# A change to a kernel

A Trainium2 kernel in Tile. Each change is traced through the code before it is run; then its result is given, and at the end why.

## The inputs

From the reference program:

~~~python
D_MODEL = 1024
BATCH = 1
SEQ = 512
DEPTH = 1
HEAD_DIM = 64
N_HEADS_NSA = 8
N_KV_NSA = 2
GROUP_NSA = N_HEADS_NSA // N_KV_NSA
N_HEADS_FOX = 8
MIX_WIDTH = (N_HEADS_NSA + N_HEADS_FOX) * HEAD_DIM
NSA_Q_W = N_HEADS_NSA * HEAD_DIM
NSA_KV_W = N_KV_NSA * HEAD_DIM
FOX_W = N_HEADS_FOX * HEAD_DIM
PROJ_SIZES = (NSA_Q_W, NSA_KV_W, NSA_KV_W, NSA_KV_W, NSA_KV_W, NSA_KV_W, NSA_KV_W,
              3 * N_HEADS_NSA, FOX_W, FOX_W, FOX_W, N_HEADS_FOX)
IN_WIDTH = sum(PROJ_SIZES)
D_FF = 2816
D_PLE = 256
ROPE_THETA = 500000.0
ROT_DIM = HEAD_DIM // 4
CMP_BLOCK = 32
CMP_STRIDE = 16
CMP_HIDDEN = 256
SEL_BLOCK = 64
SEL_TOPK = 16
WINDOW = 512
NSA_Q_BLOCK = 32
FOX_Q_BLOCK = 128
FORCED_SCORE = 1e6
EPS = 1e-6
NEG = -1e30
N_META = 16
HGRN_HEADS = 8
HGRN_EXPAND = 128
HGRN_FDIM = HGRN_HEADS * HGRN_EXPAND
HGRN_VDIM = D_MODEL
HGRN_HEAD_V = HGRN_VDIM // HGRN_HEADS
CONV_DIM = D_MODEL
CONV_WIDTH = 3
FFN_CONV_WIDTH = 3
CHUNK = 64
IN_TOTAL = sum(IN_SIZES)
def setup_inputs(seed=0):
    out = dict(first_inputs(seed))
    for name, value in second_inputs(seed + 1).items():
        if name != "x":
            out[name + "_2"] = value
    return out
def setup_inputs(seed=0):
    import zlib
    import numpy as np
    out = dict(_drawn_inputs(seed))
    spreads = {}
    factors = {'q_norm_nsa': 2.757,
     'k_norm_cmp': 3.819,
     'k_norm_slc': 5.796,
     'k_norm_win': 6.628,
     'cmp_pos_k': 8.0,
     'cmp_pos_v': 3.469,
     'ffn2_norm': 3.491,
     'ple_gate_norm': 6.872,
     'ple_norm': 2.844,
     'lb_param_2': 8.0,
     'attn_norm_w_2': 4.246,
     'hgrn_norm_w_2': 61.747,
     'ffn_norm_w_2': 26.692,
     'ffn_conv_b_2': 40.075,
     'final_norm_w_2': 7.79}
    for name, (base, spread) in spreads.items():
        noise = np.random.default_rng([zlib.crc32(name.encode()), seed]).standard_normal(out[name].shape)
        drawn = base * np.exp(spread * noise) if base else spread * noise
        out[name] = jnp.asarray(drawn.astype(out[name].dtype))
    for name, factor in factors.items():
        out[name] = (out[name] * factor).astype(out[name].dtype)
    return out
~~~

## The kernel

This version passes the check below. Parts that the changes do not touch are left out, as marked.

~~~python
from contextlib import ExitStack
import numpy as np
import concourse.bass as bass
import concourse.tile as tile
from concourse import mybir
FT = mybir.dt.float32
FR = mybir.dt.float32r
AF = mybir.ActivationFunctionType
OP = mybir.AluOpType
AX = mybir.AxisListType
SEQ, DM, DFF, META = 512, 1024, 2816, 16
T2 = SEQ + META
PRE = 4
CUT = META - PRE
TN = SEQ + PRE
TC = TN + 4
KB = DM // 128
FB = DFF // 128
HB = FB // 2
EPS = 1e-6
BIG = 1e30
LEVELS = (16, 8, 4, 2, 1)
NS, NZ, NPROB = 10, 3, 6
HALF_GROUPS = {"kk": (768, 1024), "qa0": (0, 128), "cc": (512, 640), "qa1": (256, 384), "vf0": (2328, 2456),
               "vf1": (2584, 2712), "kf0": (1816, 1944), "qf0": (1304, 1432), "kf1": (2072, 2200), "qf1": (1560, 1688)}
ATT_ORDER = ["cc", "kk", "qa0", "cmp_k", "qa1", "cmp_v", "kf0", "qf0", "kf1", "qf1", "vf0", "vf1"]
PCOLS = [("ffn1_norm", 8), ("mix_norm", 8), ("ffn2_norm", 8), ("ple_gate_norm", 8), ("ple_norm", 8),
# ... lines 28 to 32 left out
POFF = {}
# ... lines 34 to 37 left out
PW = _o
KCOLS = [("cos", 64), ("sin", 64), ("causal", 512), ("mcmp", 128), ("vcmp", 4), ("sel", 8)]
KOFF = {}
_o = 0
for _n, _w in KCOLS:
    KOFF[_n] = (_o, _w)
    _o += _w
KW = _o
class Clocks:
    ENGINES = ("PE", "DVE", "ACT", "POOL")
    HOP = {("ACT", "ACT"): 143.0, ("ACT", "DVE"): 142.0, ("ACT", "PE"): 270.0, ("DVE", "DVE"): 127.0, ("DVE", "ACT"): 128.0,
           ("DVE", "PE"): 250.0, ("PE", "ACT"): 197.0, ("PE", "DVE"): 196.0, ("PE", "PE"): 0.0}
    SETTLED = 250.0
    def __init__(self):
        self.free = dict.fromkeys(self.ENGINES, 0.0)
        self.hop = {e: np.array([self.HOP.get((f, e), 200.0) for f in self.ENGINES]) for e in self.ENGINES}
        self.marks, self.names, self.counts, self.index = {}, {}, {}, {}
        self.last = self.skip = 0.0
    def now(self):
        return max(self.free["PE"], self.skip)
    def spot(self, ap):
        t = ap.tensor
        step, parts = ap.ap[0]
        if t.name not in self.names:
            n = self.counts[t.tag] = self.counts.get(t.tag, -1) + 1
            self.names[t.name] = key = (t.tag, n % max(t.bufs or 1, 1))
            if key not in self.marks:
                self.marks[key] = np.full((2, len(self.ENGINES), 4, step), -1e9)
        start, o = divmod(ap.offset, step)
        dims = tuple(ap.ap[1:])
        if (o, dims) not in self.index:
            x = np.array([o])
            for s, c in dims:
                x = np.unique((x[:, None] + s * np.arange(c)).ravel())
            self.index[o, dims] = slice(x[0], x[-1] + 1) if len(x) == x[-1] - x[0] + 1 else x
        return self.marks[self.names[t.name]], slice(start // 32, (start + parts - 1) // 32 + 1), self.index[o, dims]
    def written(self, ap):
        m, q, x = self.spot(ap)
        return m[0, :, q, x].max() + self.SETTLED
    def issue(self, eng, cost, reads, writes):
        t = self.free[eng]
        e, hop = self.ENGINES.index(eng), self.hop[eng]
        reads, writes = [self.spot(a) for a in reads], [self.spot(a) for a in writes]
        for m, q, x in reads:
            t = max(t, (m[0][:, q, x].max(axis=(1, 2)) + hop).max())
        for m, q, x in writes:
            t = max(t, (m[:, :, q, x].max(axis=(0, 2, 3)) + hop).max())
        end = self.free[eng] = t + cost
        for k, spots in ((1, reads), (0, writes)):
            for m, q, x in spots:
                m[k, e, q, x] = end
        self.last = max(self.last, end)
def _free_size(ap):
    n = 1
    for c in ap.shape[1:]:
        n *= c
    return n
class Engine:
    def __init__(self, engine, name, clocks):
        self._engine, self._name, self._clocks = engine, name, clocks
    def __getattr__(self, fn):
        f = getattr(self._engine, fn)
        def call(*a, **k):
            r = f(*a, **k)
            if fn != "dma_start":
                self._note(fn, a, k)
            return r
        return call
    def _note(self, fn, a, k):
        if fn == "preload_act_table_set":
            self._clocks.issue(self._name, 1283.0, [], [])
            return
        args = list(a) + [v for n, v in k.items() if n not in ("out", "accum_out")]
        if "out" in k:
            args.insert(0, k["out"])
        aps = [x for x in args if isinstance(x, bass.AP)]
        outs, ins = aps[:1], aps[1:]
        n = max(_free_size(x) for x in aps[:2])
        scalars = sum(_free_size(x) == 1 for x in ins[1:])
        if "accum_out" in k:
            outs = outs + [k["accum_out"]]
        psum = [x.space == bass.MemoryType.PSUM for x in ins[:1] + outs[:1]]
        if self._name == "PE":
            n, m = _free_size(outs[0]), _free_size(ins[0])
            load = m / 1.2
            if fn == "transpose":
                cost = max(n / 1.2, load) + 2
            elif ins[0].dtype == FR:
                cost = max(n / 2.4, load) + 3
            else:
                cost = 2 * max(n / 1.2, load) + 4
        elif self._name == "ACT":
            cost = (51 if psum[0] else 93) + n * 0.833 + 93 * (scalars > 0 or "accum_out" in k)
        elif self._name == "DVE":
            if fn == "memset":
# ... lines 133 to 142 left out
class Slots:
    def __init__(self, clocks, n):
        self.clocks = clocks
        self.free = {i: 0.0 for i in range(n)}
    def ready(self, keep=0):
        now = self.clocks.now()
        return sum(t <= now for t in self.free.values()) > keep
    def get(self, keep=0, low=False):
        now = self.clocks.now()
        if not self.ready(keep):
            return None
        i = min(self.free, key=lambda j: (self.free[j] > now, j) if low else (self.free[j], j))
        del self.free[i]
        return i
    def give(self, i, when=None):
        assert i not in self.free
        self.free[i] = self.clocks.last if when is None else when
class Stream:
    def __init__(self, nc, vector, scalar, pool, specs, raw_bufs=4, ahead=2):
        self.nc, self.vector, self.scalar, self.pool, self.specs = nc, vector, scalar, pool, specs
        self.raw_bufs, self.ahead = raw_bufs, ahead
        self.raw, self.parts, self.kept = {}, {}, {}
        self.nd = self.ns = self.i = self.held = 0
    def load(self):
        ap, split = self.specs[self.nd]
        n = ap.shape[1]
        t = self.pool.tile([128, 1024], FT, name="wraw", tag="wraw", bufs=self.raw_bufs)
        self.nc.sync.dma_start(t[:, :n], ap)
        self.raw[self.nd] = t
        self.nd += 1
    def split(self):
        j = self.ns
        n = self.specs[j][0].shape[1]
        raw = self.raw[j]
        if self.specs[j][1]:
            if j in self.kept:
                hi, lo = (self.kept[j].tile([128, 1024], FR, name=x) for x in ("khi", "klo"))
            else:
                hi, lo = (self.pool.tile([128, 1024], FR, name=x, tag=x, bufs=self.ahead + 1) for x in ("whi", "wlo"))
            self.scalar.activation(hi[:, :n], raw[:, :n], AF.Copy)
            self.vector.tensor_sub(lo[:, :n], raw[:, :n], hi[:, :n].bitcast(FT))
            self.parts[j] = (hi, lo)
            del self.raw[j]
        self.ns += 1
    def keep(self, j, pool):
        self.kept[j] = pool
    def advance(self):
        while self.ns < min(self.i + self.ahead - self.held, len(self.specs)):
            while self.nd <= self.ns:
                self.load()
            self.split()
        low = min(self.raw) if self.raw else self.nd
        while self.nd < len(self.specs) and self.nd - low < self.raw_bufs:
            self.load()
    def get(self):
        while self.ns <= self.i:
            while self.nd <= self.ns:
                self.load()
            self.split()
        j = self.i
        self.i += 1
        if self.specs[j][1]:
            return self.parts.pop(j)
        return self.raw.pop(j)
def build(tc, A, out, dbg=None):
    nc = tc.nc
    M = Clocks()
    V, S, P, G = (Engine(e, n, M) for e, n in ((nc.vector, "DVE"), (nc.scalar, "ACT"), (nc.tensor, "PE"),
                                               (nc.gpsimd, "POOL")))
    ctx = ExitStack()
    base = ctx.enter_context(tc.tile_pool(name="base", bufs=1))
    wp = ctx.enter_context(tc.tile_pool(name="wp", bufs=1))
    ctx.enter_context(tc.manual_schedule())
    specs = []
    def add(ap, split=True):
        specs.append((ap, split))
    def add_down(w):
        def half(hf):
            for fb in range(KB):
                add(w[hf * KB + fb][:, :6 * 128])
                add(w[hf * KB + fb][:, 6 * 128:])
        return half
    def add_ffn(wg, wu, wd):
        half = add_down(wd)
        for hf in range(2):
            for f in range(HB):
                add(wg[hf * HB + f])
                add(wu[hf * HB + f])
            half(hf)
    add_ffn(A["ffn1_wg"], A["ffn1_wu"], A["ffn1_wd"])
    specs[0:1] = [(A["ffn1_wg"][0][:, c:c + 512], True) for c in (0, 512)]
    for a, b in ((0, 3), (3, 6), (6, 8)):
        add(A["w_aux"][:, a * 288:b * 288])
    for what in ATT_ORDER:
# ... lines 237 to 239 left out
        else:
            for c in range(2):
                add(A["w_half"][2 * list(HALF_GROUPS).index(what) + c])
    for half in range(2):
        for i in range(KB):
# ... lines 245 to 251 left out
    def in2_order(cb):
        if cb == 0:
            return "i q f g a gb c x b".split()
        return ("f q" if cb == KB - 1 else "q f").split() + "i g a gb c x b".split()
    for cb in range(KB):
        for name in in2_order(cb):
            add(A["w_in_2"][IN2.index(name) * KB + cb])
    first_out2 = len(specs)
    for i in range(KB):
        add(A["w_out_2"][i])
# ... lines 262 to 267 left out
    h = base.tile([128, KB, T2], FT, name="h")
    X0 = (base.tile([128, KB, T2], FR, name="x0h"), base.tile([128, KB, T2], FR, name="x0l"))
    X1 = (base.tile([128, KB, T2], FR, name="x1h"), base.tile([128, KB, T2], FR, name="x1l"))
    ssq = base.tile([128, T2], FT, name="ssq")
    rB = base.tile([128, T2], FT, name="rB")
    rtok = base.tile([128, 5], FT, name="rtok")
    par = base.tile([128, PW], FT, name="par")
    ident = base.tile([128, 128], FT, name="ident")
    ones = base.tile([128, 128], FT, name="ones")
    onesr = base.tile([128, 128], FR, name="onesr")
    def pc(name, j=0, rows=128):
        o, w = POFF[name]
        return par[:rows, o + j:o + j + 1]
    G.dma_start(ident, A["ident"])
    G.dma_start(h[:, :, :META], A["meta"].rearrange("p (k t) -> p k t", k=KB))
    V.memset(ones, 1.0)
    V.tensor_copy(onesr, ones)
    ws = Stream(nc, V, S, wp, specs)
    class Task:
        def __init__(self, gen, ready):
            self.gen, self.ready, self.cond = gen, ready, None
        def runnable(self, now):
            return self.ready <= now and (self.cond is None or self.cond())
        def advance(self):
            M.last = 0.0
            try:
                self.cond = next(self.gen)
                self.ready = M.last
            except StopIteration:
                tasks.remove(self)
    tasks, slots = [], []
    def spawn(gen, ready=0.0):
        tasks.append(Task(gen, ready))
    def service():
        moved = True
        while moved:
            moved = False
            for t in list(tasks):
                if t in tasks and t.runnable(M.now()):
                    t.advance()
                    moved = True
    def force():
# ... lines 310 to 312 left out
        times += [w + M.SETTLED for w in M.free.values() if w + M.SETTLED > now]
        if not times:
            def line(g):
                while g.gi_yieldfrom is not None and hasattr(g.gi_yieldfrom, "gi_frame"):
                    g = g.gi_yieldfrom
                return g.__name__, g.gi_frame.f_lineno
            raise RuntimeError(f"nothing left to wait for: {[(line(t.gen), t.ready) for t in tasks]} {now}")
        M.skip = min(times)
        service()
    def wait(cond):
        while not cond():
            service()
            if not cond():
                force()
    def drain():
        wait(lambda: not tasks)
    class Handle:
        def __init__(self, store, i, t):
            self.store, self.i, self.t = store, i, t
        def free(self):
            self.store.slots.give(self.i)
    class Store:
        def __init__(self, pool, name, n, shape, dt=FT):
            self.pools = pool if isinstance(pool, list) else [pool] * n
            self.name, self.shape, self.dt = name, shape, dt
            self.slots = Slots(M, n)
            slots.append(self.slots)
        def close(self):
            slots.remove(self.slots)
        def drop(self, ids):
            wait(lambda: all(i in self.slots.free for i in ids))
            for i in ids:
                del self.slots.free[i]
        def get(self, keep=0, low=False):
            i = self.slots.get(keep, low)
            if i is None:
                return None
            n = f"{self.name}{i}"
            return Handle(self, i, self.pools[i].tile(self.shape, self.dt, name=n, tag=n, bufs=1))
        def take(self, keep=0):
            while True:
                x = self.get(keep)
                if x is not None:
                    return x
                yield lambda: self.slots.ready(keep)
        def grab(self, low=False):
            wait(self.slots.ready)
            return self.get(0, low)
    sets = {"now": None}
    def table(want):
        if sets["now"] != want:
            S.preload_act_table_set(want)
            sets["now"] = want
    def act(o, i, fn, exact=False, **kw):
        want = {AF.Exp: "natural_log_exp_and_others", AF.Ln: "natural_log_exp_and_others",
                AF.Silu: "silu_and_others", AF.Sigmoid: "sigmoid_and_others"}.get(fn)
        if fn == AF.Ln and exact:
            want = "natural_log"
        if want:
            table(want)
        return S.activation(o, i, fn, **kw)
    def mm3(ps, w, x, first, last):
        (hi, lo), (x_hi, x_lo) = w, x
        for n, (a, b) in enumerate(((hi, x_hi), (hi, x_lo), (lo, x_hi))):
            for p, c in ps:
                P.matmul(p, a, b[:, c], start=first and n == 0, stop=last and n == 2)
    def wk(w, k, n=128):
        return w[0][:, k * n:(k + 1) * n], w[1][:, k * n:(k + 1) * n]
    def run(pieces, ev=None):
        for i, p in enumerate(pieces):
            p()
            if i == len(pieces) // 2:
                ws.advance()
            service()
        if ev is not None:
            spawn(ev, M.free["PE"])
            service()
    def pieces_of(ps, w, x, ks=range(KB), first=0, last=KB - 1, step=1, off=0):
        ks = list(ks)
        def xs(k):
            return x[k] if isinstance(x, list) else (x[0][:, k], x[1][:, k])
        def piece(part):
            def f():
                for k in part:
                    mm3(ps, wk(w, k - off), xs(k), k == first, k == last)
            return f
        return [piece(ks[i:i + step]) for i in range(0, len(ks), step)]
    def refine(r, v, t, wide=None):
        V.scalar_tensor_tensor(t, r, -0.5, r, op0=OP.mult, op1=OP.mult)
        V.tensor_mul(t, t, v)
        if wide is None:
            V.scalar_tensor_tensor(r, t, 1.5, r, op0=OP.add, op1=OP.mult)
        else:
            o, shape = wide
            V.scalar_tensor_tensor(o, t[..., None].to_broadcast(shape), 1.5, r[..., None].to_broadcast(shape),
                                   op0=OP.add, op1=OP.mult)
    def rsqrt(r, v, t, wide=None):
        yield
        act(r, v, AF.Ln)
        act(r, r, AF.Exp, scale=-0.5)
        yield
        refine(r, v, t, wide)
    class Norm:
        def __init__(self, gain, c0, n, x, pool):
            self.gain, self.c0, self.n, self.x, self.pool = gain, c0, n, x, pool
            self.count = 0
        def prep(self, kb):
            self.parts(kb)
            yield
            self.square(kb)
        def parts(self, kb):
            c = slice(self.c0, self.c0 + self.n)
            if self.x is not None:
                xh, xl = (t[:, kb, :self.n] for t in self.x)
                S.activation(xh, h[:, kb, c], AF.Copy, scale=pc(self.gain, kb))
                V.scalar_tensor_tensor(xl, h[:, kb, c], pc(self.gain, kb), xh.bitcast(FT), op0=OP.mult,
                                       op1=OP.subtract)
        def square(self, kb):
            c = slice(self.c0, self.c0 + self.n)
            if self.count == 0:
                S.activation(ssq[:, :self.n], h[:, kb, c], AF.Square)
            else:
                sq = self.pool.tile([128, T2], FT, name="sq", tag="sq", bufs=2)
                S.activation(sq[:, :self.n], h[:, kb, c], AF.Square)
                V.tensor_add(ssq[:, :self.n], ssq[:, :self.n], sq[:, :self.n])
            self.count += 1
        def factors(self, banks, pool):
            yield lambda: self.count == KB and M.written(ssq[:, :self.n]) <= M.now()
            yield from wide_factors(ssq, self.n, rB, banks, pool)
        def token_factors(self, banks, **k):
            yield lambda: self.count == KB and M.written(ssq[:, :self.n]) <= M.now()
            yield from row_factors(ssq, self.n, rtok, banks, **k)
    def tok_blocks(n):
        if n == SEQ:
            return [(j, j * 128, 128) for j in range(4)]
        return [(4, 0, META)] + [(j, META + j * 128, 128) for j in range(4)]
    def wide_factors(src, n, dst, banks, pool):
        hi = pool.tile([128, T2], FR, name="nhi")[:, :n]
        lo = pool.tile([128, T2], FR, name="nlo")[:, :n]
        v = pool.tile([128, T2], FT, name="nwv")[:, :n]
        t = pool.tile([128, T2], FT, name="nwt")[:, :n]
        dst = dst[:, :n]
        S.activation(hi, src[:, :n], AF.Copy)
        yield
        V.tensor_sub(lo, src[:, :n], hi.bitcast(FT))
        yield
        for c in ([slice(0, n)] if n <= 512 else [slice(0, n // 2), slice(n // 2, n)]):
            b = yield from banks.take()
            d = b.t[:, :c.stop - c.start]
            for i, x in enumerate((hi, lo)):
                P.matmul(d, onesr, x[:, c], start=i == 0, stop=i == 1)
            yield
# ... lines 465 to 467 left out
    def row_factors(src, n, r, banks, dst=None, keep_v=None):
# ... lines 469 to 474 left out
        v = base.tile([128, 8], FT, name="nv", tag="nv", bufs=2)
        t = base.tile([128, 8], FT, name="nt", tag="nt", bufs=2)
        v, t, r = v[:, :nj], t[:, :nj], r[:, :nj]
        V.tensor_scalar(v, ps[:, :nj], 1.0 / DM, EPS, op0=OP.mult, op1=OP.add)
        if keep_v is not None:
            V.tensor_scalar(keep_v, v, EPS, None, op0=OP.mult)
        b.free()
# ... lines 482 to 493 left out
    def down_proj(hid, evac, accs):
        for fb in range(KB):
            b = accs.grab()
            ps = [(b.t, c512)]
            run(pieces_of(ps, ws.get(), hid, range(0, 6), 0, HB - 1))
            run(pieces_of(ps, ws.get(), hid, range(6, HB), 0, HB - 1, off=6), evac(fb, b))
    def ffn(norm, next_norm, pool, extra=None):
        n = SEQ
        hh = pool.tile([128, HB, n], FR, name="hh")
        hl = pool.tile([128, HB, n], FR, name="hl")
        def glu(f, g_, u_):
            yield lambda: state["rB"]
            g = pool.tile([128, n], FT, name="g", bufs=2)
            u = pool.tile([128, n], FT, name="u", bufs=2)
# ... lines 508 to 519 left out
        def evac(hf):
            def one(fb, b):
                hs = h[:, fb, META:]
                V.scalar_tensor_tensor(hs, b.t, 0.5, hs, op0=OP.mult, op1=OP.add)
                b.free()
                if hf:
                    yield
                    yield from next_norm.prep(fb)
                yield
            return one
        state = {"rB": False}
        def factors():
            yield from norm.factors(banks, pool)
            state["rB"] = True
        def up(b):
            if ws.i < 2:
                run(pieces_of([(b.t, c512)], ws.get(), norm.x, range(4)))
                return pieces_of([(b.t, c512)], ws.get(), norm.x, range(4, 8), off=4)
            return pieces_of([(b.t, c512)], ws.get(), norm.x)
        spawn(factors())
        for hf in range(2):
            for f in range(HB):
# ... lines 542 to 544 left out
                run(up(u_), glu(f, g_, u_))
                if extra is not None and hf == 0 and f == 5:
                    extra()
            down_proj((hh, hl), evac(hf), banks)
    c512 = slice(0, SEQ)
    PS = bass.MemoryType.PSUM
    ps_a, ps_b = ctx.enter_context(ExitStack()), ctx.enter_context(ExitStack())
    pa_ = ps_a.enter_context(tc.tile_pool(name="psa", bufs=1, space=PS, side="right"))
    pb_ = ps_b.enter_context(tc.tile_pool(name="psb", bufs=1, space=PS, side="left"))
    banks = Store([pa_] * 4 + [pb_] * 4, "b", 8, [128, 512])
    with tc.tile_pool(name="ffn1", bufs=1) as pool:
# ... lines 556 to 563 left out
        for kb in range(KB):
            n0.parts(kb)
            if kb in (0, 1, 4):
                ws.split()
# ... lines 568 to 573 left out
    with tc.tile_pool(name="att", bufs=1) as pool:
        kc = pool.tile([128, KW], FT, name="kconst")
        G.dma_start(kc, A["kconst"])
        def kk(name):
            o, w = KOFF[name]
            return kc[:, o:o + w]
        selr = pool.tile([40, 8], FR, name="selr")
        CC = pool.tile([40, SEQ], FR, name="CC")
        VF = pool.tile([128, 4, 8, 65], FT, name="VF")
        VS = pool.tile([128, 4, 4, 65], FT, name="VS")
        GF = pool.tile([128, 4, 32], FT, name="GF")
        G3 = pool.tile([128, 4, 24], FT, name="G3")
        G0V = pool.tile([128, 4, 8], FT, name="G0V")
        OA = pool.tile([128, 4, 512], FT, name="OA")
        OB = pool.tile([128, 4, 512], FT, name="OB")
        cols = pool.tile([128, 4], FT, name="cols")
        tabs = pool.tile([128, 3, 2, 4, 16], FT, name="tabs")
        e2 = pool.tile([128, 4], FT, name="e2")
        KC = pool.tile([128, 2, 2, 32], FR, name="KC")
        VBD = pool.tile([64, 2, 128], FT, name="VBD")
        w2 = pool.tile([128, 2, 2, 64], FT, name="w2")
# ... lines 595 to 609 left out
        def seen(*aps):
            return lambda: all(M.written(a) <= M.now() for a in aps)
# ... lines 612 to 657 left out
        def proj_aux():
            bs = [banks.grab() for _ in range(4)]
            k = 0
            for nk in (3, 3, 2):
                w = ws.get()
                def piece(k, i, w=w):
                    def f():
                        hi, lo = wk(w, i, 288)
                        for t in range(4):
                            c = slice(t * 128, (t + 1) * 128)
                            for n, (a, b) in enumerate(((X0[0], hi), (X0[0], lo), (X0[1], hi))):
                                P.matmul(bs[t].t[:, :288], a[:, k, c], b, start=k == 0 and n == 0,
                                         stop=k == KB - 1 and n == 2)
                    return f
# ... lines 672 to 689 left out
        def ev_vf(bs, half):
            yield lambda: done["rB"]
            for t in range(4):
                src = bs[t // 2].t[:, (t % 2) * 256:(t % 2) * 256 + 256].rearrange("p (a d) -> p a d", a=4)
                S.activation(VF[:, t, 4 * half:4 * half + 4, 0:64], src, AF.Copy, scale=rtok[:, t:t + 1])
                if t % 2:
                    bs[t // 2].free()
                yield
            done["vf", half] = True
        def proj_half(ev):
            bs = [banks.grab() for _ in range(2)]
            for wi in range(2):
                w = ws.get()
                def piece(k, i, w=w):
                    def f():
                        hi, lo = wk(w, i, 256)
                        for t in range(4):
                            c = slice(t * 128, (t + 1) * 128)
                            d = bs[t // 2].t[:, (t % 2) * 256:(t % 2) * 256 + 256]
                            for n, (a, b) in enumerate(((X0[0], hi), (X0[0], lo), (X0[1], hi))):
                                P.matmul(d, a[:, k, c], b, start=k == 0 and n == 0 and t % 2 == 0,
                                         stop=k == KB - 1 and n == 2, skip_group_check=True)
                    return f
                run([piece(4 * wi + i, i) for i in range(4)], ev(bs) if wi else None)
        def halves(a):
            return slice(64 * a, 64 * a + 64), slice(64 - 64 * a, 128 - 64 * a)
        def stack(n, keep=0):
            while not stacks.ready(n + keep - 1):
                yield lambda: stacks.ready(n + keep - 1)
            r = [stacks.get() for _ in range(n)]
            return [(i, stack_tiles[i]) for i in r]
        def split_q(z, col, r):
            for a in range(2):
                me, ot = halves(a)
                S.activation(r[a][1][me], z[me], AF.Copy, scale=col[me])
            yield
            for a in range(2):
                me, ot = halves(a)
                V.scalar_tensor_tensor(r[a][1][ot], z[me], col[me], r[a][1][me].bitcast(FT), op0=OP.mult, op1=OP.subtract)
            yield
        def split_k(z, col, r):
            for a in range(2):
                me, ot = halves(a)
                S.activation(r[2 * a][1][me], z[me], AF.Copy, scale=col[me])
            yield
            for a in range(2):
                me, ot = halves(a)
                kh, kl = r[2 * a][1], r[2 * a + 1][1]
                V.scalar_tensor_tensor(kl[me], z[me], col[me], kh[me].bitcast(FT), op0=OP.mult, op1=OP.subtract)
                S.activation(kh[ot], kh[me].bitcast(FT), AF.Copy)
            yield
        def double_k(r, out):
            for a in range(2):
                me, ot = halves(a)
                (i, kh), (j, kl) = r[2 * a:2 * a + 2]
                S.activation(kl[ot], kl[me].bitcast(FT), AF.Copy)
                out.append(((i, j), (kh, kl)))
            yield
        def rotate(z, cos, sin, nh):
            tmp = pool.tile([128, 4, 4, 16], FT, name="rtmp")
            for a in (0, 8):
                V.tensor_tensor(tmp[:, :, :nh, a:a + 8], z[:, :, :, 8 - a:16 - a],
                                sin[:, :, None, a:a + 8].to_broadcast([128, 4, nh, 8]), op=OP.mult)
            z16 = z[:, :, :, 0:16]
            V.tensor_tensor(z16, z16, cos[:, :, None, :].to_broadcast([128, 4, nh, 16]), op=OP.mult)
            V.tensor_add(z16, z16, tmp[:, :, :nh])
        def turn_pair(hz, p, b):
            z = hz.t.rearrange("p (t c) -> p t c", t=4)
            for t in range(4):
                P.transpose(b.t[:, t * 128:t * 128 + 128], z[:, t, p * 128:p * 128 + 128], ident)
        def qk_half(hz, tables, pairs):
            def g(bs):
# ... lines 762 to 764 left out
                vru = pool.tile([128, 3, 4, 4], FT, name="vru", bufs=4)
# ... lines 766 to 770 left out
                for i in range(2):
                    t2 = slice(2 * i, 2 * i + 2)
                    V.tensor_tensor(z[:, t2], bs[i].t.rearrange("p (t h d) -> p t h d", t=2, h=4),
                                    r[:, t2, :, None].to_broadcast([128, 2, 4, 64]), op=OP.mult)
# ... lines 775 to 782 left out
        def pair(hz, p, left, kind, j, col):
# ... lines 784 to 794 left out
            left[0] -= 1
            if not left[0]:
                hz.free()
            yield
# ... lines 799 to 833 left out
        def starter():
            while True:
                yield lambda: queue and flying["n"] < NPROB and sc.slots.ready(2)
                flying["n"] += 1
                spawn(unit(queue.pop(0), sc.get()))
        def unit(u, hp):
# ... lines 840 to 846 left out
            P.matmul(s.t[:, :n], lq, k[1][:, :n], start=False, stop=extra is None)
            if extra is not None:
                P.matmul(s.t[:, :n], selr[:, extra:extra + 1].to_broadcast([40, 128]), CC[:, :n],
                         start=False, stop=True)
# ... lines 851 to 853 left out
            mn = pool.tile([128, 1], FT, name="mn", bufs=8)
# ... lines 855 to 875 left out
            rc = pool.tile([128, 1], FT, name="rc", bufs=8)
# ... lines 877 to 881 left out
        def user(ids, n):
            uses.setdefault(ids, 0)
            if n:
                uses[ids] += n
            def f():
                uses[ids] -= 1
                if not uses[ids]:
                    for i in ids:
                        stacks.give(i)
            return f
        foxq = [0] * 4
        def fox_after(qt):
            foxq[qt] += 1
            if foxq[qt] == 8:
                spawn(out_norm(OB, "out_norm_fox", qt, normed))
        def fox_units(j, qs):
            fr = [(user((qs[a][0],), 4), user(ks["f", j][a][0], 4)) for a in range(2)]
            for qt in (3, 2, 1, 0):
                for a in range(2):
                    hd = 2 * j + a
                    def fin(o, rc, qt=qt, hd=hd):
                        S.activation(OB[:, qt, hd * 64:hd * 64 + 64], o[:, :64], AF.Copy, scale=rc)
                    queue.append(dict(q=qs[a][1], k=ks["f", j][a][1], qt=qt, head=hd, free=fr[a], fin=fin,
                                      after=lambda qt=qt: fox_after(qt), v=lambda kb, hd=hd: VF[:, kb, hd, :], ready=lambda: done["vf", j // 2]))
        nsaq = [0] * 4
        def nsa_after(qt):
            nsaq[qt] += 1
            if nsaq[qt] == 20:
                done["nsa"] += 1
# ... lines 911 to 920 left out
                        def fin(o, rc, qt=qt, hd=hd, kind=kind):
                            V.tensor_mul(rc, rc, G3[:, qt, hd * 3 + 1 + kind:hd * 3 + 2 + kind])
                            d = OA[:, qt, hd * 64:hd * 64 + 64]
                            V.scalar_tensor_tensor(d, o[:, :64], rc, d, op0=OP.mult, op1=OP.add)
# ... lines 925 to 929 left out
        def fox_queue(j, r):
            yield lambda: nsa["n"] == 4 and done["aux"]
            fox_units(j, r)
        def nsa_queue():
            for j in range(4):
                yield lambda: j in qn and ("n", 0) in ks and ("n", 1) in ks and done["aux"]
                nsa_units(j)
                nsa["n"] += 1
        def cmp_sink(which, z):
# ... lines 939 to 941 left out
            for kv in range(2):
                for a in range(2):
                    src = z[64 * kv:64 * kv + 64]
                    src = bass.AP(tensor=src.tensor, offset=src.offset + a, ap=[src.ap[0], [2, 16], [16, 31]])
                    pos = par[64 * kv:64 * kv + 64, o + a * 16:o + a * 16 + 16]
                    V.tensor_tensor(t[64 * a:64 * a + 64, :, kv * 32:kv * 32 + 31], src,
# ... lines 948 to 950 left out
        def cmp_hidden(which, out_gen):
# ... lines 952 to 954 left out
            def ev():
                hd = pool.tile([128, 2, 2, 64], FT, name=f"cmph{which}")
# ... lines 957 to 969 left out
                def piece(jb, c=c, w=w):
                    def f():
                        for r in range(4 * c, 4 * c + 4):
                            o = (r % 4) * 256 + jb * 128
                            P.matmul(bs[jb].t[:, :64], w[:, o:o + 128], t[:, r, :], start=r == 0, stop=r == 15)
                    return f
                run([piece(0), piece(1)], ev() if c == 3 else None)
        def cmp_out(hd, which, po):
            for jb in range(2):
                P.matmul(po[:64, :64], hd[:, jb], w2[:, which, jb], start=jb == 0, stop=jb == 1)
        def cmp_k_gen(hd):
# ... lines 981 to 983 left out
            z = pool.tile([64, 64], FT, name="ckz")
            sq = pool.tile([64, 64], FT, name="cks")
            ss = pool.tile([64, 4], FT, name="ckr")
# ... lines 987 to 995 left out
            kz = pool.tile([64, 2, 32], FT, name="ckt")
# ... lines 997 to 1006 left out
        def cmp_v_gen(hd):
            b = yield from banks.take(1)
            cmp_out(hd, 1, b.t)
            yield
            for kv in range(2):
                for a in range(2):
                    V.tensor_copy(VBD[32 * a:32 * a + 32, kv, 64 * a:64 * a + 64], b.t[32 * kv:32 * kv + 32, :64])
            b.free()
            done["cv"] = True
        def cmp_attend(j):
# ... lines 1017 to 1025 left out
            e = pool.tile([128, 4, 2, 32], FT, name="ce", bufs=2)
            m8 = pool.tile([128, 4, 2], FT, name="cm", bufs=2)
            r8 = pool.tile([128, 4, 2], FT, name="cr", bufs=2)
# ... lines 1029 to 1062 left out
        def cmp_all():
            yield lambda: done["ck"] and done["cv"] and done["aux"]
            for j in range(4):
                yield lambda: j in qfree
                yield from cmp_attend(j)
        def out_norm(o, gain, t, dest):
            hz = yield from sc.take()
            ss = pool.tile([128, 4], FT, name="oss", bufs=4)
# ... lines 1071 to 1087 left out
            yield
            c = slice(t * 128, t * 128 + 128)
            S.activation(dest[0][:, :, c], z, AF.Copy)
            yield
# ... lines 1092 to 1096 left out
        def nsa_norm(t):
            yield lambda: nsaq[t] == 20
            yield from out_norm(OA, "out_norm_nsa", t, na)
        def ev_out(fb, b, norm=None):
            hs = h[:, fb, META:]
            V.tensor_add(hs, b.t, hs)
            b.free()
            yield
            if norm is not None:
                yield from norm.prep(fb)
        def mix_factors():
            yield from nmix.token_factors(banks, keep_v=e2)
            done["rB"] = True
# ... lines 1110 to 1134 left out
        done["proj"] = True
        wait(lambda: len(na[2]) == 4)
        for fb in range(KB):
            b = banks.grab()
            run(pieces_of([(b.t, c512)], ws.get(), X0, range(4), 0, 3), ev_out(fb, b))
        half = []
        for fb in range(2):
            wait(lambda: {2, 3} <= normed[2])
            half.append((banks.grab(), ws.get()))
            ws.held = fb
            run(pieces_of([(half[fb][0].t[:, 256:], slice(256, 512))], half[fb][1], X0, range(4, 8), 4, 7, off=4))
        wait(lambda: len(normed[2]) == 4)
        tasks[:] = [t for t in tasks if t.gen.__name__ != "starter"]
        drain()
# ... lines 1149 to 1153 left out
    ppool = pp.enter_context(tc.tile_pool(name="pp", bufs=1))
    ph = ppool.tile([128, 2, SEQ], FR, name="ph")
    pl = ppool.tile([128, 2, SEQ], FR, name="pl")
    pr = ppool.tile([128, 2, SEQ], FT, name="pr")
    G.dma_start(pr, A["p"].rearrange("p (k t) -> p k t", k=2))
    with tc.tile_pool(name="ffn2", bufs=1) as pool:
        n2 = Norm("ffn2_norm", META, SEQ, X1, pool)
        nple = Norm("ple_gate_norm", META, SEQ, X0, pool)
        for fb in range(KB):
            if fb < 2:
                b, w = half[fb]
                run(pieces_of([(b.t[:, :256], slice(0, 256))], w, X0, range(4, 8), 4, 7, off=4), ev_out(fb, b, n2))
                ws.held = 0
                continue
# ... lines 1168 to 1173 left out
    with tc.tile_pool(name="ple", bufs=1) as pool:
        eT = pool.tile([128, KB, SEQ], FT, name="eT")
        ess = pool.tile([128, SEQ], FT, name="ess")
        rE = pool.tile([128, SEQ], FT, name="rE")
        nat = Norm("attn_norm_w_2", 0, T2, X1, pool)
        done = {"e": 0, "scaled": 0, "rB": False}
        def ev_e(fb, b):
            S.activation(eT[:, fb], b.t, AF.Copy)
            sq = pool.tile([128, SEQ], FT, name="sqe", bufs=2)
            S.activation(ess if fb == 0 else sq, b.t, AF.Square)
            b.free()
            yield
            if fb:
                V.tensor_add(ess, ess, sq)
            done["e"] += 1
        def ev_gate(fb, b):
            yield lambda: done["rB"]
            z = pool.tile([128, SEQ], FT, name="z", bufs=3)
# ... lines 1192 to 1201 left out
        def e_factors():
            yield lambda: done["e"] == KB
            yield lambda: M.written(ess) <= M.now()
            yield from wide_factors(ess, SEQ, rE, banks, pool)
            for fb in range(KB):
                yield
                e = eT[:, fb]
                V.scalar_tensor_tensor(e, e, pc("ple_norm", fb), rE, op0=OP.mult, op1=OP.mult)
                done["scaled"] += 1
        def gate_factors():
            yield from nple.factors(banks, pool)
            done["rB"] = True
        spawn(gate_factors())
        spawn(e_factors())
        for c in range(2):
            w = ws.get()
            for f in range(4):
                b = banks.grab()
                def piece(b=b, f=f, w=w):
                    for k in range(2):
                        hi, lo = wk(w, k, 512)
                        fs = slice(f * 128, f * 128 + 128)
                        mm3([(b.t, c512)], (hi[:, fs], lo[:, fs]), (ph[:, k], pl[:, k]), k == 0, k == 1)
                run([piece], ev_e(c * 4 + f, b))
        for fb in range(KB):
# ... lines 1227 to 1235 left out
    def pv2(ps, n):
        return ps[:, :, :n // 2]
    def r2(t):
        return t.rearrange("p (a n) -> p a n", a=2)
    def proj2(ps, n, end, w, x, *a):
        m = n // 2
        if not isinstance(ps, list):
            ps = [ps[:, i] for i in range(2)]
        return pieces_of([(ps[i][:, :m], slice(end - n + i * m, end - n + i * m + m)) for i in range(2)], w, x, *a)
    ps_c = ctx.enter_context(tc.tile_pool(name="psc", bufs=1, space=PS, side="left"))
    accs = Store(ps_c, "acc", 2, [128, 2, 512])
    with tc.tile_pool(name="hgrn", bufs=1) as pool:
        mh, ml = X0
        kc = pool.tile([128, 192 + T2], FT, name="k2")
        G.dma_start(kc, A["kconst2"])
        mD, reset = kc[:, :192].rearrange("p (l t) -> p l t", l=6), kc[:, 192:]
        lb = pool.tile([128, 8], FT, name="lb")
        lb1 = pool.tile([128, 8], FT, name="lb1")
        rB2 = pool.tile([128, TC], FT, name="rB2")
        ATs = []
        for i in range(2):
            t = pool.tile([128, 4, 128], FT, name=f"AT{i}")
            G.memset(t, 0.0)
            ATs.append(t)
        CX = []
        for i in range(2):
            CX.append(pool.tile([128, TC], FT, name=f"CX{i}"))
# ... lines 1263 to 1271 left out
        def start2():
# ... lines 1273 to 1278 left out
            t0 = pool.tile([128, 8], FT, name="lbt0")
            t1 = pool.tile([128, 8], FT, name="lbt1")
# ... lines 1281 to 1291 left out
        WIDTH = {"f": T2, "i": T2, "c": TC, "x": TC}
        def ev_scale(st, name, fn=None):
            def g(b):
# ... lines 1295 to 1302 left out
                yield
                if fn is not None:
                    act(x.t, x.t, fn)
                    yield
                st[name] = x
            return g
        def ev_v(st):
            def g(b):
                x = yield from stores["i"].take()
                S.activation(r2(x.t), pv2(b.t, T2), AF.Copy)
                b.free()
                yield
                st["i"] = x
            return g
        def ev_c(st):
            def g(b):
                z = CX[st["cb"] % 2]
                V.tensor_mul(r2(z), pv2(b.t, TC), r2(rB2))
                b.free()
                st["c"] = z
                yield
            return g
# ... lines 1325 to 1340 left out
            def g(b):
                x = yield from stores["yb"].take()
                t = x.t
                V.tensor_mul(r2(t), pv2(b.t, TN), r2(rB[:, CUT:]))
                b.free()
                yield lambda: "conv" in st and "gated" in st
                V.tensor_mul(t, t, st["conv"].t)
                V.tensor_mul(t, t, st["gb"].t)
                st["conv"].free()
                st["gb"].free()
                st["yb"] = x
                yield
            return g
        def ev_gates(st):
            def g(b):
# ... lines 1356 to 1359 left out
                last = st["cb"] == KB - 1
                if not last:
                    act(st["f"].t, st["f"].t, AF.Sigmoid)
                act(st["a"].t, st["a"].t, AF.Sigmoid)
                yield
                act(x.t, x.t, AF.Sigmoid)
                if not last:
                    act(st["q"].t, st["q"].t, AF.Silu)
                act(st["g"].t, st["g"].t, AF.Silu)
                if not last:
                    spawn(hgrn(st))
                yield
# ... lines 1372 to 1376 left out
        MAIN = slice(META, T2)
        def blocks(t, hs):
            a = t if hs <= 8 else t[:, MAIN]
            return a.rearrange("p (b two s) -> p b two s", two=2, s=hs)
        def ctile(t, c):
            return t[:, META + 128 * c:META + 128 * (c + 1)]
        def hgrn(st):
# ... lines 1384 to 1420 left out
            def diag(li, lhs, rhs):
                for c in range(4):
                    d = pd[c // 2].t[:, (c % 2) * 192 + li * 32:(c % 2) * 192 + li * 32 + 32]
                    for b in range(4):
                        o = META + 128 * c + 32 * b
                        if li:
                            P.matmul(d[32 * b:32 * b + 32], lhs[:, o:o + 32], rhs[:, o:o + 32], start=True, stop=True)
                        else:
                            P.matmul(d[32 * b:32 * b + 16, 16:], lhs[:, o:o + 16], rhs[:, o + 16:o + 32],
                                     start=True, stop=True)
                if li:
                    P.matmul(md[:, li - 1], lhs[:, :META], rhs[:, CUT:META], start=True, stop=True)
            def level(hs):
                hx = yield from stores["X"].take()
                x = hx.t
                xb, gb, kb_, qb = (blocks(a, hs) for a in (x, gc, k, q))
                ref = gb[:, :, 0, hs - 1:hs].to_broadcast([128, xb.shape[1], hs])
                V.tensor_tensor(xb[:, :, 0], ref, gb[:, :, 0], op=OP.subtract)
                V.tensor_tensor(xb[:, :, 1], gb[:, :, 1], ref, op=OP.subtract)
# ... lines 1440 to 1470 left out
            rd = pool.tile([128, 4, 32], FT, name="rd")
            tmm = pool.tile([META, 5, PRE], FT, name="tmm")
            am = pool.tile([META, PRE], FT, name="am")
# ... lines 1474 to 1479 left out
            for i in range(2):
                tm = pool.tile([128, 2, 5, 32], FT, name="tm")
# ... lines 1482 to 1514 left out
            nv = pool.tile([128, 3, 8], FT, name="hnv", bufs=2)
# ... lines 1516 to 1528 left out
            om_ = pool.tile([PRE, 128], FT, name="om", bufs=2)
# ... lines 1530 to 1598 left out
        def part(groups, end, x, a, b):
            for bs, w, n, ev in groups:
                run(proj2(bs[0].t if len(bs) == 1 else [x_.t for x_ in bs], n, end, w, x, range(a, b), 0, 7),
                    ev(*bs) if b == KB else None)
# ... lines 1603 to 1623 left out
        def ev_out2(fb, *bs):
            hs = r2(h[:, fb, CUT:])
            if len(bs) == 1:
                V.tensor_add(hs, pv2(bs[0].t, TN), hs)
            else:
                for i, b in enumerate(bs):
                    V.tensor_add(hs[:, i], b.t[:, :TN // 2], hs[:, i])
            for b in bs:
                b.free()
            yield
            yield from nf.prep(fb)
# ... lines 1635 to 1644 left out
        ws.held = 1
# ... lines 1646 to 1648 left out
        ws.held = 0
# ... lines 1650 to 1660 left out
    ps_d = ctx.enter_context(tc.tile_pool(name="psd", bufs=1, space=PS, side="right"))
    accs = Store(ps_c, "acc", 2, [128, 2, 512])
    banks = Store(ps_d, "h", 4, [128, 512])
    with tc.tile_pool(name="ffn3", bufs=1) as pool:
        hh = pool.tile([128, HB, SEQ], FR, name="hh")
        hl = pool.tile([128, HB, SEQ], FR, name="hl")
        PA = [pool.tile([128, TN], FT, name=f"PA{i}") for i in range(2)]
        done = {"rB": False, "last": False}
        def act3(f, ff, pa, pb):
# ... lines 1670 to 1673 left out
            t = pool.tile([128, SEQ], FT, name="t3", bufs=2)
            u = pool.tile([128, SEQ], FT, name="u3", bufs=2)
# ... lines 1676 to 1690 left out
        last = pool.tile([128, SEQ], FT, name="last")
        def final():
# ... lines 1693 to 1695 left out
            v, r, t = (pool.tile([128, 4], FT, name=n_) for n_ in ("fv", "fr", "ft"))
# ... lines 1697 to 1717 left out
            def one(fb, b):
                hs = h[:, fb, META:]
                V.tensor_add(hs, b.t, hs)
                b.free()
                yield
                if hf and fb < KB - 1:
                    nfin.square(fb)
                elif hf:
                    S.activation(last, h[:, fb, META:], AF.Square)
                    yield
                    done["last"] = True
            return one
        def factors3():
            yield from nf.factors(banks, pool)
            done["rB"] = True
# ... lines 1733 to 1744 left out
def _cols(v):
    v = np.asarray(v).reshape(-1)
    return v.reshape(-1, 128).T
def _fm(w):
    k, f = w.shape
    return np.ascontiguousarray(w.reshape(k // 128, 128, f // 128, 128).transpose(2, 1, 0, 3)).reshape(f // 128, 128, k)
def _down(w):
    a = w.reshape(2, HB, 128, KB, 128).transpose(0, 3, 2, 1, 4)
    return np.ascontiguousarray(a).reshape(2 * KB, 128, HB * 128)
def layout(I):
    g = {k: np.asarray(v) for k, v in I.items()}
    A = {}
# ... lines 1757 to 1780 left out
    parts = []
    for n, wd in PCOLS:
# ... lines 1783 to 1785 left out
        elif n == "rot_gains":
            a = np.concatenate([g[m].reshape(64)[:16] for m in ("q_norm_nsa", "k_norm_slc", "k_norm_win")])
            parts.append(np.tile(a[None, :], (128, 1)))
# ... lines 1789 to 1821 left out
    md = np.tile(md, (4, 1, 1)).reshape(128, -1)
# ... lines 1823 to 1826 left out
def kernel(**inputs):
# ... lines 1828 to 1831 left out
    A = {n[3:]: nc.dram_tensor(n, a.shape, mybir.dt.from_np(a.dtype), kind="ExternalInput").ap()
         for n, a in arrays.items()}
    out = nc.dram_tensor("out", (128, KB * SEQ), FT, kind="ExternalOutput").ap()
# ... lines 1835 to 1840 left out
~~~

## The check

Each version is built for the chip and then run in the instruction-level simulator with its race detector on. The run must end, and the outputs must be finite and agree with the reference within bounds. A version can fail by a data race, a semaphore race, a deadlock, NaN or inf, wrong values, a read of memory that it has not written, or a refusal by the build. The simulator fills memory that was never written with NaN and refuses most reads of bytes that still belong to an earlier tile. Tile gives a tile its slot at its first write; tiles of one tag take their slots in the order in which the code first writes them, while other ready work may be reordered; a deadlock over slots is found when the kernel is built.

## Change 1, to the kernel above

~~~diff
--- before.py
+++ after.py
@@ -55,14 +55,17 @@
         self.last = self.skip = 0.0
     def now(self):
         return max(self.free["PE"], self.skip)
+    def turn(self, ap, bufs):
+        t = ap.tensor
+        n = self.counts[t.tag] = self.counts.get(t.tag, -1) + 1
+        self.names[t.name] = t.tag, n % bufs
+        return ap
     def spot(self, ap):
         t = ap.tensor
         step, parts = ap.ap[0]
-        if t.name not in self.names:
-            n = self.counts[t.tag] = self.counts.get(t.tag, -1) + 1
-            self.names[t.name] = key = (t.tag, n % max(t.bufs or 1, 1))
-            if key not in self.marks:
-                self.marks[key] = np.full((2, len(self.ENGINES), 4, step), -1e9)
+        key = self.names.get(t.name, t.name)
+        if key not in self.marks:
+            self.marks[key] = np.full((2, len(self.ENGINES), 4, step), -1e9)
         start, o = divmod(ap.offset, step)
         dims = tuple(ap.ap[1:])
         if (o, dims) not in self.index:
@@ -70,7 +73,7 @@
             for s, c in dims:
                 x = np.unique((x[:, None] + s * np.arange(c)).ravel())
             self.index[o, dims] = slice(x[0], x[-1] + 1) if len(x) == x[-1] - x[0] + 1 else x
-        return self.marks[self.names[t.name]], slice(start // 32, (start + parts - 1) // 32 + 1), self.index[o, dims]
+        return self.marks[key], slice(start // 32, (start + parts - 1) // 32 + 1), self.index[o, dims]
     def written(self, ap):
         m, q, x = self.spot(ap)
         return m[0, :, q, x].max() + self.SETTLED
@@ -158,8 +161,8 @@
         assert i not in self.free
         self.free[i] = self.clocks.last if when is None else when
 class Stream:
-    def __init__(self, nc, vector, scalar, pool, specs, raw_bufs=4, ahead=2):
-        self.nc, self.vector, self.scalar, self.pool, self.specs = nc, vector, scalar, pool, specs
+    def __init__(self, nc, clocks, vector, scalar, pool, specs, raw_bufs=4, ahead=2):
+        self.nc, self.clocks, self.vector, self.scalar, self.pool, self.specs = nc, clocks, vector, scalar, pool, specs
         self.raw_bufs, self.ahead = raw_bufs, ahead
         self.raw, self.parts, self.kept = {}, {}, {}
         self.nd = self.ns = self.i = self.held = 0
@@ -178,7 +181,9 @@
             if j in self.kept:
                 hi, lo = (self.kept[j].tile([128, 1024], FR, name=x) for x in ("khi", "klo"))
             else:
-                hi, lo = (self.pool.tile([128, 1024], FR, name=x, tag=x, bufs=self.ahead + 1) for x in ("whi", "wlo"))
+                n = self.ahead + 1
+                hi, lo = (self.clocks.turn(self.pool.tile([128, 1024], FR, name=x, tag=x, bufs=n), n)
+                          for x in ("whi", "wlo"))
             self.scalar.activation(hi[:, :n], raw[:, :n], AF.Copy)
             self.vector.tensor_sub(lo[:, :n], raw[:, :n], hi[:, :n].bitcast(FT))
             self.parts[j] = (hi, lo)
@@ -282,7 +287,7 @@
     G.dma_start(h[:, :, :META], A["meta"].rearrange("p (k t) -> p k t", k=KB))
     V.memset(ones, 1.0)
     V.tensor_copy(onesr, ones)
-    ws = Stream(nc, V, S, wp, specs)
+    ws = Stream(nc, M, V, S, wp, specs)
     class Task:
         def __init__(self, gen, ready):
             self.gen, self.ready, self.cond = gen, ready, None
@@ -348,7 +353,7 @@
             if i is None:
                 return None
             n = f"{self.name}{i}"
-            return Handle(self, i, self.pools[i].tile(self.shape, self.dt, name=n, tag=n, bufs=1))
+            return Handle(self, i, M.turn(self.pools[i].tile(self.shape, self.dt, name=n, tag=n, bufs=1), 1))
         def take(self, keep=0):
             while True:
                 x = self.get(keep)
~~~

### Trace

1. The diff, hunk by hunk.
- Hunk 1: adds `Clocks.turn(ap, bufs)`, which counts tiles per tag and records `names[t.name] = (tag, n % bufs)`. `spot` no longer assigns names and uses `key = self.names.get(t.name, t.name)`. Host timing model only.
- Hunk 2: `spot` returns `self.marks[key]`. Host timing model only.
- Hunk 3: `Stream.__init__` takes `clocks`.
- Hunk 4: in `split`, the branch for specs that are not kept gains `n = self.ahead + 1`. The tiles `whi` and `wlo` ([128, 1024] FR, tags `whi`/`wlo`, bufs 3) pass through `turn`. The name `n` is also used by the two instructions below the branch.
- Hunk 5: `Stream(nc, M, V, S, wp, specs)` passes `M`.
- Hunk 6: `Store.get` passes each new tile (PSUM banks, SBUF stores, bufs 1) through `M.turn(..., 1)`.

2. Hunks 3 and 5: the argument order is `nc, clocks, vector, scalar, pool, specs` against the call `nc, M, V, S, wp, specs`. The tuple assignment pairs six names with six values in the same order. The two match.

3. Is `ap.tensor` valid on the value that `pool.tile` returns? The passing code hands whole tiles to engines, as in `V.memset(ones, 1.0)` and `V.tensor_copy(onesr, ones)`. `_note` selects them by `isinstance(x, bass.AP)`, then computes `max(_free_size(x) for x in aps[:2])`, which would fail on an empty list for the memset. So a whole tile is an AP. `spot` already read `ap.tensor`, `t.tag` and `t.name` from APs. `turn` uses only these and returns `ap` itself, so `Handle.t` and `hi`, `lo` stay the same objects.

4. Hunks 1, 2 and 6: what changes in the model? Store tiles and `whi`/`wlo` keep a key per (tag, slot). Every other tile is now keyed by `t.name`. The marks arrays are sized by `step` at first sight of a key. For tiles under `turn`, the keys are those of before: tag `b0` to `b7` with `n % 1 = 0`, and `whi` with `n % 3`. The marks feed `M.free`, `M.written`, `M.now` and so the order in which tasks emit instructions. They create no semaphore. Tile derives waits from the access history of the tiles, so a changed estimate moves emission order and leaves each read-after-write tracked. Whether a changed order could tie up slots depends on `force` and the task bodies, which are partly left out.

5. Hunk 4: which `n` do the two instructions see? `split` opens with `n = self.specs[j][0].shape[1]`, the width of the weight piece. The else branch now sets `n = self.ahead + 1`. `ahead` defaults to 2 and the call gives no other value, so `n = 3`. The assignment is in the body of `split`, not inside the generator expression, so it rebinds the same local. Then follow `self.scalar.activation(hi[:, :n], raw[:, :n], AF.Copy)` and `self.vector.tensor_sub(lo[:, :n], raw[:, :n], hi[:, :n].bitcast(FT))`. Both now cover columns 0 to 2 only.

6. Trips of `split`.
- j = 0: `specs[0:1]` was replaced by `A["ffn1_wg"][0][:, c:c + 512]` for c = 0 and 512, split True. Width 512, written 3 columns. `load` keeps its own `n` and fills `raw[:, :512]` in full.
- j = 1: width 512, written 3.
- j = 2: `ffn1_wu[0]`, width 1024 by `_fm`, written 3.
- A middle spec such as a `w_aux` piece: width 3 × 288 = 864, written 3.
- `w_out_2[i]` and the later specs: the same, unless `j in self.kept`. The calls of `keep` are not printed. No printed line keeps an `ffn1` spec, and the whole first FFN runs on `ws.get()`.
The shapes of output and inputs agree at [128, 3], so the instructions themselves are well formed. An element offset of 0 meets alignment.

7. Who reads `hi` and `lo`? In `ffn`, `up(b)` with `ws.i < 2` runs `pieces_of([(b.t, c512)], ws.get(), norm.x, range(4))`. For k = 0, `wk(w, 0)` returns `w[0][:, 0:128]` and `w[1][:, 0:128]`. `mm3` issues `P.matmul(p, a, b[:, c], start=True, ...)` with `a = hi[:, 0:128]` as the stationary operand. Columns 0 to 2 were written under this tile. Columns 3 to 127 were not. For k = 1, 2, 3 the operand is columns 128 to 511, with no written byte.

8. What do those bytes hold at that read? The first three `whi` tiles take the three slots of the tag in pool `wp`, and no printed line writes those slots earlier. They are memory that was never written. The matmul waits only for the 3-column activation, so no race is involved: no instruction writes columns 3 onward at all. From j = 3 the slots are reused, and columns 3 onward still have no writer under the new tile.

9. Does the simulator stop at the read or carry NaN on? The check lists a read of memory that the version has not written as a failure of its own, and the simulator also fills such memory with NaN. The Trainium skill does not say which is reported first. If the read is refused, the run ends at the first matmul of `ffn1`. If it is let through, weight columns 3 to 127 are output features, so PSUM partitions 3 to 127 receive NaN at k = 0 and all 128 partitions at k = 1. That NaN passes through `glu`, the down projection and `h` to the output. In either case the first faulty event is the read itself.

10. Does the host model break at build time on `n = 3`? `_note` computes sizes from the [128, 3] APs, and `spot` builds a slice of three columns in a marks array of width `step` = 1024. The matmul reads index 0 to 127 of the same array, inside its bounds. The costs of the splits shrink, which changes timing estimates only. No space grows: `bufs` is 3 as before.

11. Remaining risk in `spot`: two tiles with one `t.name` and different `step` would share a marks array. The old `names` table was also looked up by `t.name`, so such a pair already resolved to one array. The new key adds no case of this kind.

12. Weighing. The rebinding of `n` is certain on every schedule and strikes at the first weight matmul of the kernel, which reads `hi[:, 0:128]` with 125 columns unwritten. A slot deadlock from the changed emission order is only possible, and nothing printed shows one. The version is expected to fail by a read of never-written SBUF, with NaN as the next most likely report.

Verdict before the run: it reads memory that it has not written, or goes out of bounds (chance of passing: 2 in 100).

### Result

The version read memory that it had not written, or went out of bounds.

~~~text
RuntimeError: Attempt to read data for sbuf tensor whi_106 (id: 21) accessed memory that's partially uninitialized
~~~

## Trying a fix

Steps 5 to 7 already found this fault. The message's `whi_106` is one of the `whi` tiles made in `split`, and "partially uninitialized" fits their 3 written columns against the 128 that the first matmul takes. A repair can leave the piece's width in `n` and give the slot count another name.

~~~diff
--- before.py
+++ after.py
@@ -182,6 +182,6 @@
                 hi, lo = (self.kept[j].tile([128, 1024], FR, name=x) for x in ("khi", "klo"))
             else:
-                n = self.ahead + 1
-                hi, lo = (self.clocks.turn(self.pool.tile([128, 1024], FR, name=x, tag=x, bufs=n), n)
+                bufs = self.ahead + 1
+                hi, lo = (self.clocks.turn(self.pool.tile([128, 1024], FR, name=x, tag=x, bufs=bufs), bufs)
                           for x in ("whi", "wlo"))
             self.scalar.activation(hi[:, :n], raw[:, :n], AF.Copy)
~~~

With `bufs` as the slot count, both instructions cover the full width from `self.specs[j][0].shape[1]` again, so every column a matmul takes is written. No space total moves. The remaining risk is the new key by `t.name`: other tiles with several bufs no longer share marks, so emission order may shift and could expose a deadlock over slots in the left-out task bodies. Tile still derives the waits, so a pass is likely. Chance of passing: 80 in 100.

The patched version passed the check.

The pass confirms that the slot count had to leave `n` alone, and that the new marks keys led to no slot deadlock in this build; the patched version was not run on a chip. The patch cures the fault: both splits write the full width again. It adds no ordering and gives up no part of the change. No run tested the `spot` and `Store.get` hunks alone.

## Why change 1 failed

The rule is Python's: a function body has one local per name. Here `n` bounds every slice in the two instructions below the branch. The matmul's width is set elsewhere, by the default `n=128` of `wk`, so it did not shrink with the writes. Before the change, `self.ahead + 1` went straight into `bufs=` and `n` kept the width.

By the code, a chip would be harmed too (not run): the matmuls would take stale SBUF bytes as weights.

The trace in hindsight. Step 5 decided it and holds; step 7 followed it to the operand of the matmul.

The failing run settles step 9: the simulator stops at the read instead of carrying NaN on. It also bears out steps 2, 3 and 10, since the build went through. The patched version keeps the new `turn` and `spot`, so the slot deadlock left open in steps 4 and 12 and the shared array of step 11 did not show there.

Step 4 rested on left-out task bodies and on `force`, step 6 on the unprinted calls of `keep`, and step 8 on there being no unprinted writer of the `whi` slots.

To carry over. When an edit adds a local assignment inside a function, search the rest of that function for the same name. If it bounds a slice such as `[:, :n]`, compare the columns now written with the columns the consumer reads.
